# A change to a kernel

A Trainium2 kernel in raw Bass. Each change is traced through the code before it is run; then its result is given, and at the end why.

## The inputs

From the reference program:

~~~python
D_MODEL = 1024
BATCH = 1
SEQ = 512
DEPTH = 2
GRID_W = 64
CTX_LEN = 256
N_MIXERS = 2
N_FNET_LAYERS = (DEPTH + 1) // 2
N_RWKV_LAYERS = DEPTH // 2
N_VRES_LAYERS = N_RWKV_LAYERS - 1
FNET_GROUPS = 4
FNET_GROUP_DIM = D_MODEL // FNET_GROUPS
HEAD_SIZE = 64
N_HEADS = D_MODEL // HEAD_SIZE
D_DECAY_LORA = 64
D_AAA_LORA = 64
D_MV_LORA = 32
D_GATE_LORA = 128
N_DIRS = 2
N_EXPERTS = 16
D_EXPERT = 1024
CAPACITY_FACTOR = 2
NORM_EPS = 1e-6
LNX_EPS = 64e-5
HEAD_DIM = 64
N_GROUP_HEADS = 4
GROUP_WIDTH = N_GROUP_HEADS * HEAD_DIM
MIX_WIDTH = 4 * GROUP_WIDTH
MLA_Q_RANK = 256
MLA_KV_RANK = 128
MLA_NOPE = 64
MLA_ROPE = 32
MLA_V = 64
SWA_KV_HEADS = 2
SWA_WINDOW = 128
IDX_HEADS = 8
IDX_DIM = 32
DSA_TOPK = 256
FOX_HEADS = 4
D_FF = 4 * D_MODEL
ROPE_THETA = 10000.0
Q_BLOCK = 128
EPS = 1e-6
IN_WIDTH = sum(IN_SPLITS)
_drawn_inputs = setup_inputs
def setup_inputs(seed=0):
    out = dict(first_inputs(seed))
    for name, value in second_inputs(seed + 1).items():
        if name != "x":
            out[name + "_2"] = value
    return out
def setup_inputs(seed=0):
    import zlib
    import numpy as np
    out = dict(_drawn_inputs(seed))
    spreads = {}
    factors = {'ada_b': 3.033,
     'fnet_bo': 7.535,
     'rw_w1': 3.38,
     'rw_w2': 3.361,
     'rw_lnx_b': 8.0,
     'mla_q_norm_2': 8.0,
     'mla_kv_norm_2': 5.794,
     'swa_sinks_2': 8.0,
     'fox_b_f_2': 3.88}
    for name, (base, spread) in spreads.items():
        noise = np.random.default_rng([zlib.crc32(name.encode()), seed]).standard_normal(out[name].shape)
        drawn = base * np.exp(spread * noise) if base else spread * noise
        out[name] = __import__('jax').numpy.asarray(drawn.astype(out[name].dtype))
    for name, factor in factors.items():
        out[name] = (out[name] * factor).astype(out[name].dtype)
    return out
~~~

## The kernel

This version passes the check below. Parts that the changes do not touch are left out, as marked.

~~~python
import concourse.bass as bass
from concourse import mybir
from contextlib import ExitStack, contextmanager
import math
import numpy as np
D = 1024
KT = D // 128
NX, NC = 512, 256
NE = 16
CAPX, CAPC = 2 * NX // NE, 2 * NC // NE
FILL = CAPX + CAPC
HALF = 512
RING = 3
# ... lines 14 to 17 left out
CH, GC = 64, 4
NCH, NCX = (NX + NC) // CH, NX // CH
# ... lines 20 to 26 left out
for _name, _w in [("c", 16), ("ada_b", 96), ("norm_g", 32), ("fnet_bo", 8), ("final_g", 8), ("mix", 48),
                  ("rwp", 81), ("router", 256), ("layer2", 54), ("final2", 8)]:
# ... lines 29 to 33 left out
for _name, _w in [("ident", 128), ("ones", 128), ("headones", 128), ("iota_row", CAPX), ("rows", 6),
                  ("chunk", 780), ("level", 12 * CH), ("strict", 2 * CH), ("incl", 2 * CH),
                   ("eye2", CH)]:
    TAB1[_name] = (_n, _n + _w)
# ... lines 38 to 41 left out
for _name, _w in [("cos64", 512), ("sin64", 512), ("cos32", 512), ("sin32", 512), ("rot64", 128), ("rot32", 128),
                  ("causal", 896), ("hide", 256), ("upto", 896)]:
    TAB2[_name] = (_n, _n + _w)
# ... lines 45 to 48 left out
for _name, _w in [("C", 2 * 129), ("S", 2 * 128), ("cx", 2 * 257), ("cc", 129), ("sx", 2 * 255), ("sc", 127), ("alt", 386), ("w128", 1024)]:
    FN[_name] = (_n, _n + _w)
# ... lines 51 to 58 left out
RK_PE, RK_DVE, RK_ACT, RK_POOL = [], [], [], []
for _d in range(2):
    _a = 1 - _d
    _z = [("z", _a, _j) for _j in range(1, 12)]
    RK_PE += [("vt", 0), ("vt", 1)] if _d == 0 else []
    RK_PE += [("x0", _d, 0), ("pre", _a, 0), ("pre", _a, 1), ("x0", _d, 1), ("x0", _d, 2)]
    RK_PE += [("mv", _d, _b) for _b in range(3)] + [("kn", 0), ("kn", 1)] * _d
    for _l in range(1, 6):
        RK_PE += [("T", _d, _l, _b) for _b in range(3)]
# ... lines 68 to 77 stand in the diff
    for _l in range(1, 6):
        for _b in range(3):
            RK_DVE += [("XX", _d, _l, _b)] + [_z.pop(0) for _ in range(min(1, len(_z)))]
        RK_DVE += {1: [("scan", _a)] + [("kkn",)] * _d, 2: [("kdk", _a), ("bdk", _a), ("ksm", _a)] + [("yn",)] * _d,
# ... lines 82 to 118 stand in the diff
        RK_FREE[_name] = {_b: [(_e, _s, _was - _before) for _e, _s in _steps] for _b in RK_READ[_name] if _b in _last
                          for _was, _steps in [_last[_b]]}
        for _b, _steps in RK_READ[_name].items():
            _last[_b] = (_before, _steps)
def rk_count(order, p, name):
    return p * len(order) + (len(order) + place_in(order, name))
# ... lines 125 to 131 left out
AT_PE += _index(2, 0) + [("x", "bk")] + _index(2, 1) + [("rot", "akr"), ("x", "bq0"), ("rot", "bk")] + _index(3, 0)
# ... lines 133 to 142 left out
AT_DVE += _index(1, 0) + _index(1, 1) + [("u", "akr")] + _index(2, 0) + [("u", "bk")] + _index(2, 1) + [("r", "akr"), ("nrm",)]
AT_DVE += [("u", "bq0"), ("r", "bk")] + _index(3, 0) + [("u", "qr0"), ("u", "qr1"), ("r", "bq0"), ("u", "bq1")] + _index(3, 1)
# ... lines 145 to 156 left out
AT_BANK, AT_FREE = {}, {}
_read = {}
for _j, _name in enumerate(AT_PE):
    _k = _name[0]
    _b = {"L": _name[-1], "T": 4 + _name[-1] % 2 if _k == "T" else 0, "A": 6, "OT": 7}.get(_k, _j % 8)
# ... lines 162 to 164 left out
    if _name in (("uq", 2), ("uq", 3)):
# ... lines 166 to 173 left out
        self.order, self.last = order, 0
    def next(self, *name):
        at = place_in(self.order, name)
        n, self.last = at - self.last, at
        assert n > 0, name
        return n
    def one(self, *name):
        n = self.next(*name)
        assert n == 1, name
        return n
    def rest(self):
        n, self.last = len(self.order) - self.last, 0
# ... lines 186 to 232 left out
        self.bank, self.width = 0, 8
# ... lines 234 to 237 left out
    def next(self, name):
        self.t[name].n += 1
        return self.t[name].at()
    def first_bank(self):
        self.bank = 0
# ... lines 243 to 267 left out
        first = {k: t.n for k, t in self.t.items()}
# ... lines 269 to 279 left out
def build(nc, slabs_d, vecs_d, tabs1_d, tabs2_d, aux_d, lora_d, x_d, ctx_d, out_d, kv_d):
# ... lines 281 to 285 left out
    with stack:
        def sb(name, shape):
# ... lines 288 to 299 left out
        P = [stack.enter_context(nc.psum_tensor(f"bank{i}", [128, 512], f32)) for i in range(8)]
        slab_loaded = [sem(f"slab_loaded{s}") for s in range(2 * RING)]
        at_pe, at_dve, at_act, pe_steps = (sem(n) for n in ("at_pe", "at_dve", "at_act", "pe_steps"))
        rk_pe, rk_dve, rk_act, rk_pool = (sem(n) for n in ("rk_pe", "rk_dve", "rk_act", "rk_pool"))
# ... lines 304 to 313 left out
        class K:
            wrong = set()
            banks = P
# ... lines 317 to 414 left out
        vtile, o = cut(work, o, 768), o + 768
# ... lines 416 to 429 left out
        NT, MT = [], []
        for names in (NT, MT, NT, MT):
            names.append(cut(work, o, NCH, CH))
            o += 768
        T = MT
        bd, o = cut(work, o, 768), o + 768
        kd, o = cut(work, o, 768), o + 768
# ... lines 437 to 440 left out
        XX, o = cut(work, o, 2, NCH, CH), o + 2 * 768
        NL, o = cut(work, o, NCH, CH), o + 768
        WU, o = cut(work, o, NCH, 2 * CH), o + 2 * 768
        Vt, o = cut(work, o, NCH, CH), o + 768
        kn, o = cut(work, o, 768), o + 768
        ksum, o = cut(work, o, NX), o + NX
        ksr, o = cut(work, o, NX), o + NX
        bonus, o = cut(work, o, NX), o + NX
        assert o <= rw0 + 2 * KT * 768 + 3 * 768, o
        X, XT = XX[:, 0, :, :], XX[:, 1, :, :]
        lw65, Lx65, Rev65 = (z.rearrange("p (c n) -> p c n", c=NCH) for z in (lw, Lx, Rev))
        hxf, hcf, rcf = flat(hx), flat(hc), flat(resc)
        E0 = ADA_SLABS + FNET_SLABS + LATE_SLABS + NE * EXPERT_SLABS + LATEST_SLABS
        ring_a, ring_b = (flat(ring[(E0 + q) % RING]) for q in (5, 6))
        BK, AM, QB, QK = [], [], [], []
        for z in (hxf, ring_a):
            o = 0
            for names, *shape in ((BK, NCH, 2 * CH), (AM, NCH, 2 * CH), (QB, NCX, CH), (QK, NCX, CH)):
                names.append(cut(z, o, *shape))
# ... lines 460 to 465 stand in the diff
        for z in (hcf, rcf):
            At.append(z[:, 0:768].rearrange("p (c n) -> p c n", c=NCH))
            Bc.append(z[:, 768:1536].rearrange("p (c n) -> p c n", c=NCH))
            Rt.append(z[:, 1536:2048].rearrange("p (c n) -> p c n", c=NCX))
        eye2 = tab("eye2")
# ... lines 471 to 481 left out
        S, o = cut(work, o, HEADS, NX), o + HEADS * NX
# ... lines 483 to 531 left out
        OT = hx
# ... lines 533 to 555 left out
        def ex_count(order, l, i, name, first=0):
# ... lines 557 to 575 left out
        CHUNKED = "p (c n) -> p c n"
        def rk_done(engine, p, *name):
            order = {"pe": RK_PE, "dve": RK_DVE, "act": RK_ACT, "pool": RK_POOL}[engine]
            return {"pe": rk_pe, "dve": rk_dve, "act": rk_act, "pool": rk_pool}[engine], rk_count(order, p, name)
        def rk_bank(*name):
            return P[list(RK_READ[name])[0]]
        block = stack.enter_context(nc.Block())
        @block.sync
        def _(sp):
# ... lines 585 to 588 left out
            def load(n, first=None):
                sp.dma_start(flat(ring[n % RING]), slabs_d[n] if first is None else slabs_d[first]).then_inc(slab_loaded[n % RING], 16)
# ... lines 591 to 597 left out
            def experts(l, first, apart):
                ahead = RING if l == 0 else 2 * RING
                others = {1: ("act", "g0"), 3: ("dve", "hid0"), 5: ("act", "g1"), 7: ("dve", "hid1"), 10: ("dve", "ys0"), 11: ("dve", "ys1")}
# ... lines 601 to 642 left out
            def load_values(p):
                sp.dma_start(vtile, kv_d[1, p]).then_inc(v_loaded, 16)
# ... lines 645 to 649 left out
            with sp.Fori(0, KT) as p:
                sp.wait_ge(*rk_done("dve", p, "ksr"))
                load_keys(p + 1)
                sp.wait_ge(*rk_done("dve", p, "res"))
                load_gate(p)
                sp.wait_ge(*rk_done("dve", p, "bonus"))
# ... lines 656 to 667 left out
        def _(pe):
# ... lines 669 to 762 left out
            for pair in range(2):
                for i, (src, at, n, part, _) in enumerate(FN_TILES):
# ... lines 765 to 768 left out
                    for q in range(2):
                        for k in range(2):
                            kt = 4 * pair + 2 * q + k
# ... lines 772 to 822 left out
            def moe(l, ctx):
# ... lines 824 to 889 left out
                with me.loop("expert_ctx" if ctx else "expert", NE // 2) as i:
# ... lines 891 to 986 left out
                    for half in range(2):
# ... lines 988 to 990 left out
                        if ctx:
                            ba, bb = bank(f"sc{half}a"), bank(f"sc{half}b")
# ... lines 993 to 1038 left out
                            results += 1
                            evicted[b] = results
                    if k < KT - 1:
                        m.then_inc(mix_used, 1)
                if what != "r":
                    pe.drain().then_inc(slab_used, 1)
# ... lines 1045 to 1056 stand in the diff
                         if not (front and (step[0] in ("bonus", "res") or engine == "act" and step in RK_ACT[:RK_ACT.index(("pw", 0))])) and not (back and step[0] != "z")]
                for engine in ("dve", "act", "pool"):
                    order = {"dve": RK_DVE, "act": RK_ACT, "pool": RK_POOL}[engine]
                    last = max(((-step[1], place_in(order, step[2:])) for step in list(after) + freed if step[0] == engine), default=None)
                    if last:
                        pe.wait_ge(*rk_done(engine, p + last[0], *order[last[1] - 1]))
                pe.sem_inc(pe_steps)
                return [P[b] for b in RK_READ[name]]
            def chunks(b):
                return range(GC * b, GC * b + GC)
            def first_levels(p, d, *groups):
                for b in groups:
                    out, = banks(p, "x0", d, b, after=[("pool", 0, "nl", d, 0, b)])
                    for q, c in enumerate(chunks(b)):
                        m = turn2(out[:, q * CH:(q + 1) * CH], NL[:, c, :])
                    m.then_inc(rk_pe, rk.one("x0", d, b))
            def turned_values(p):
                pe.wait_ge(v_loaded, p * 16 + 16)
# ... lines 1075 to 1081 stand in the diff
                    pe.wait_ge(k_loaded, p * 32 + 64)
                for h, (at, n) in enumerate(((NC, NX), (0, NC))):
                    outw, outa = banks(p, "pre", d, h)
                    pe.matmul(outw[:, 0:n], wa2[two[d], 0:128], HW[two[d], at:at + n], start=True, stop=True)
                    pe.matmul(outa[:, 0:n], wa2[two[1 - d], 128:256], HA[two[1 - d], at:at + n], start=True, stop=True).then_inc(rk_pe, rk.next("pre", d, h))
            def key_sums(p):
                for h, (at, n) in enumerate(((0, NC), (NC, NX))):
                    out, = banks(p, "kn", h, after=[("act", 0, "kq")])
                    mm(out[:, 0:n], headones, kn[:, at:at + n], 0, 1).then_inc(rk_pe, rk.next("kn", h))
            def head_sums(p, name, x, engine, step):
                out, = banks(p, name, after=[(engine, 0) + step])
                mm(out[:, :], headones, x, 0, 1).then_inc(rk_pe, rk.next(name))
            def gate_product(p):
                pe.wait_ge(g_loaded, p * 16 + 16)
                out, = banks(p, "gate", after=[("act", 0, "var")])
                mm(out[:, :], g2p, HG, 0, 1).then_inc(rk_pe, rk.next("gate"))
            def values_in(p, d):
# ... lines 1099 to 1105 stand in the diff
                    out, = banks(p, "T", d, l, b, after=[("pool", 0, "nl", d, l, b), ("dve", 0, "XX", d, l - 1, b) if l > 1 else ("dve", 0, "x0", d, b)])
                    for q, c in enumerate(chunks(b)):
                        m = heads2(out[:, q * CH:(q + 1) * CH], NL[:, c, :], X[:, c, :])
                    m.then_inc(rk_pe, rk.one("T", d, l, b))
            def level_x(p, d, l, b):
                out, = banks(p, "XX", d, l, b, after=[("act", 0, "T", d, l, b)])
                for q, c in enumerate(chunks(b)):
                    if l < 5:
                        heads2(out[:, q * CH:(q + 1) * CH], XT[:, c, :], T[d][:, c, :])
                    m = heads2(out[:, 256 + q * CH:256 + (q + 1) * CH], T[d][:, c, :], XT[:, c, :])
# ... lines 1116 to 1174 stand in the diff
                    if d == 0:
                        turned_values(p)
                    first_levels(p, d, 0)
                    lora_products(p, a)
                    first_levels(p, d, 1, 2)
# ... lines 1180 to 1182 left out
                    for l in range(1, 6):
                        level_t(p, d, l)
                        for b in range(3):
                            level_x(p, d, l, b)
                            if 3 * l + b < NCH + 2:
                                chain(p, a, 3 * l + b - 2)
                        if (d, l) == (1, 1):
                            head_sums(p, "var", sqs, "act", ("sq",))
                            head_sums(p, "bonus", ksr, "dve", ("ksr",))
                        if (d, l) == (1, 2):
                            gate_product(p)
                    scores(p, a, 0)
                    inverse_times(p, d, 0)
                    turned_keys(p, a, 0)
                    scores(p, a, 1)
                    inverse_times(p, d, 1)
                    inverse_times(p, d, 2)
# ... lines 1200 to 1210 stand in the diff
            for j in range(1, NCH):
                chain(KT, 1, j)
            head_sums(KT, "mean", Y, "dve", ("yf", 1))
            head_sums(KT, "var", sqs, "act", ("sq",))
            gate_product(KT)
            pe.wait_ge(*rk_done("dve", KT, "res"))
# ... lines 1217 to 1225 left out
            def at_ready(l, *name, after=()):
                for engine, order in (("dve", AT_DVE), ("act", AT_ACT)):
                    last = max((place_in(order, step[1:]) for step in list(after) + AT_FREE.get(name, []) if step[0] == engine), default=0)
                    if last:
                        pe.wait_ge(*at_done(engine, l, *order[last - 1]))
# ... lines 1231 to 1235 left out
            with me.loop("layer", 2) as l:
# ... lines 1237 to 1268 left out
                def logits(u, pair):
# ... lines 1270 to 1272 left out
                    outs = []
# ... lines 1274 to 1288 left out
                def turned(u, h):
# ... lines 1290 to 1294 left out
                    m.then_inc(at_pe, ak.one("T", u, h))
                def times_values(u, h):
# ... lines 1297 to 1300 left out
                    vt, vc = values(v, h)
# ... lines 1302 to 1420 left out
                def block_of(n, a, sums, b, ready=None, turned=None, made=None, between=None, last=True):
# ... lines 1422 to 1454 left out
                    term("p3", sums[3], b["b22"]).then_inc(ff_pe, 1)
# ... lines 1456 to 1479 left out
        def _(act):
# ... lines 1481 to 1528 left out
            def moe(l, ctx):
# ... lines 1530 to 1548 left out
                with me.loop("expert_ctx" if ctx else "expert", NE // 2) as i:
# ... lines 1550 to 1555 left out
                    def turned(h):
                        act.wait_ge(ex_filled, ex_pe(l, i, f"T{h}"))
# ... lines 1558 to 1599 left out
            rk = Steps(RK_ACT)
            ONE = lambda z, n=GC: z.rearrange(CHUNKED, c=n)
            def copied(p, dst, src, *name):
                act.wait_ge(*rk_done("pe", p, *({"nt": "sb"}.get(name[0], name[0]),) + name[1:]))
                act.activation(dst, src, ACT.Copy).then_inc(rk_act, rk.next(*name))
            def turned_values(p):
                copied(p, Vt[:, 0:8, :], ONE(rk_bank("vt", 0)[:, :], 8), "vt", 0)
                copied(p, Vt[:, 8:NCH, :], ONE(rk_bank("vt", 1)[:, 0:256]), "vt", 1)
            def squared_keys(p):
                act.wait_ge(k_loaded, p * 32 + 64)
                act.activation(kn, ktile, ACT.Square, scale=pp[:, 4:5]).then_inc(rk_act, rk.next("kq"))
            def sigmoids(p, d):
                act.wait_ge(*(rk_done("dve", p, "pp") if d == 0 else rk_done("dve", p - 1, "kds", 0)))
                for h, (names, lo, hi) in enumerate(((("pw", "pa"), GC, NCH), (("pwc", "pac"), 0, GC))):
                    n = (hi - lo) * CH
                    act.wait_ge(*rk_done("pe", p, "pre", d, h))
# ... lines 1616 to 1621 stand in the diff
                act.wait_ge(*rk_done("pe", p, *name))
                act.activation(dst, bank, ACT.Ln, bias=bias, scale=scale).then_inc(rk_act, rk.next(*name))
            def key_logs(p):
                logs(p, kn[:, 0:NC], rk_bank("kn", 0)[:, 0:NC], eps[:, 0:1], 1.0, "kn", 0)
                logs(p, kn[:, NC:768], rk_bank("kn", 1)[:, :], eps[:, 0:1], 1.0, "kn", 1)
            def key_roots(p):
                act.wait_ge(*rk_done("act", p, "kn", 1))
                act.activation(kn, kn, ACT.Exp, scale=-0.5).then_inc(rk_act, rk.next("kr"))
            def variance_logs(p):
                logs(p, sqs, rk_bank("var")[:, :], eps[:, 1:2], 1.0 / CH, "var")
            def variance_roots(p):
                act.wait_ge(*rk_done("act", p, "var"))
                act.activation(sqs, sqs, ACT.Exp, scale=-0.5).then_inc(rk_act, rk.next("rs"))
            def squares(p):
                act.wait_ge(*rk_done("dve", p, "cen"))
                act.activation(sqs, Yc, ACT.Square).then_inc(rk_act, rk.next("sq"))
# ... lines 1638 to 1640 left out
            def decays(p, d):
# ... lines 1642 to 1644 left out
                act.activation(Ex.rearrange(CHUNKED, c=NCX), incl[:, GC:NCH, :], ACT.Exp, scale=DECAY)
                act.activation(ETa[d].unsqueeze(2), Lx65[:, :, 64:65], ACT.Exp, scale=DECAY)
                act.activation(E3.rearrange(CHUNKED, c=NCH), incl, ACT.Exp, scale=-DECAY).then_inc(rk_act, rk.next("exps", d))
            def score_copy(p, d, b):
                if b:
                    act.wait_ge(*rk_done("pe", p, "sb", d, b))
# ... lines 1651 to 1662 stand in the diff
            for b in range(3):
                score_copy(-1, 0, b)
                key_copies(-1, 0, b)
            assert rk.rest() == 0
            for p in range(KT):
                for d in range(2):
                    a = 1 - d
                    if d == 0:
                        turned_values(p)
                    sigmoids(p, a)
                    if d == 1:
# ... lines 1674 to 1679 stand in the diff
                        if l == 1 and d == 1:
                            key_logs(p)
                            variance_logs(p)
                            key_roots(p)
                            variance_roots(p)
# ... lines 1685 to 1714 left out
            with me.loop("layer", 2) as l:
# ... lines 1716 to 1720 left out
                def copied(dst, src, *name, scale=1.0):
                    act.wait_ge(*at_done("pe", l, *name))
                    act.activation(dst, src, ACT.Copy, scale=scale).then_inc(at_act, ak.one(*name))
# ... lines 1724 to 1748 left out
                def weights_back(u, h):
# ... lines 1750 to 1752 left out
                    act.wait_ge(*at_done("pe", l, "T", u, h))
                    act.activation(copied_to, at_bank("T", u, h)[:, 0:n], ACT.Copy).then_inc(at_act, ak.one("pt", u, h))
# ... lines 1755 to 1831 left out
        def _(v):
# ... lines 1833 to 1845 left out
            def bc(x, *shape):
# ... lines 1847 to 1919 left out
            for f in range(KT):
                for part in range(2):
                    v.wait_ge(filled, me.next("filled"))
                    b = me.next_bank()
                    for res, n, j, at in ((resx, NX, 0, 0), (resc, NC, 1, (257, 255)[part])):
                        half = n // 2
                        first, last = res[:, f, part:half + 1 - part], res[:, f, n - 1:half:-1]
# ... lines 1927 to 1934 left out
            def moe(l, ctx):
# ... lines 1936 to 1957 left out
                af, am = aff[:, 0:tiles, :], amax[:, 0:tiles]
# ... lines 1959 to 2065 left out
            def shifted(k):
                dxg, dc = diffs[k % 2][:, NC:NC + NX].rearrange("p (r c) -> p r c", c=64), diffs[k % 2][:, 0:NC]
                g = hxg[:, k, :, :]
                src, dst, edge = [
# ... lines 2070 to 2120 left out
            def first_levels(p, d):
                for b in range(3):
                    v.wait_ge(*rk_done("pe", p, "x0", d, b))
                    v.tensor_tensor(X[:, GC * b:GC * b + GC, :], rk_bank("x0", d, b)[:, 0:256].rearrange(CHUNKED, c=GC),
                                    bc(eye2.unsqueeze(1), 128, GC, CH), ALU.add).then_inc(rk_dve, rk.one("x0", d, b))
            def level(p, d, l, b):
                v.wait_ge(*rk_done("pe", p, "XX", d, l, b))
                p4 = rk_bank("XX", d, l, b)[:, :].rearrange("p (x c n) -> p x c n", x=2, c=GC)
                cs_ = slice(GC * b, GC * b + GC)
                if l < 5:
                    v.tensor_tensor(XX[:, :, cs_, :], XX[:, :, cs_, :], p4, ALU.add).then_inc(rk_dve, rk.one("XX", d, l, b))
                else:
                    v.tensor_tensor(XT[:, cs_, :], XT[:, cs_, :], p4[:, 1, :, :], ALU.add).then_inc(rk_dve, rk.one("XX", d, l, b))
            def chain(p, d, j):
                v.wait_ge(*rk_done("pe", p, "z", d, j))
                if j < NCH - 1:
                    c = CHAIN[d][j]
                    v.scalar_tensor_tensor(Z[d], rk_bank("z", d, j)[:, 0:CH], ETd[d][:, c:c + 1], Bc[d][:, c, :], ALU.mult, ALU.add).then_inc(rk_dve, rk.next("z", d, j))
                else:
                    v.tensor_tensor(Y, Y, P[7][:, :], ALU.add).then_inc(rk_dve, rk.next("yf", d))
            def scan(p, d):
                v.wait_ge(*rk_done("act", p, "pac", d))
# ... lines 2143 to 2147 left out
            def normed_keys(p):
                v.wait_ge(*rk_done("act", p, "kr"))
                v.scalar_tensor_tensor(kn, ktile, column(4), kn, ALU.mult, ALU.mult).then_inc(rk_dve, rk.next("kkn"))
            def raw_keys(p, d):
                v.wait_ge(*rk_done("act", p, "ka", d))
                v.tensor_tensor(kd, kd, ktile, ALU.mult).then_inc(rk_dve, rk.next("kdk", d))
                v.wait_ge(*rk_done("dve", p if d == 0 else p - 1, "kkn"))
                v.tensor_tensor(bd, bd, kn, ALU.mult).then_inc(rk_dve, rk.one("bdk", d))
                v.wait_ge(*rk_done("dve", p, "kdk", d))
                if d == 0:
                    v.tensor_copy(ksum, kd[:, NC:768]).then_inc(rk_dve, rk.one("ksm", d))
                else:
                    v.tensor_tensor(ksum, ksum, kd[:, NC:768], ALU.add).then_inc(rk_dve, rk.one("ksm", d))
            def decayed_queries(p, d):
                v.wait_ge(*rk_done("act", p, "exps", d))
                v.scalar_tensor_tensor(ar[d][:, :, 0:CH], kn.rearrange(CHUNKED, c=NCH), -1.0, lw65[:, :, 1:65], ALU.mult, ALU.mult).then_inc(rk_dve, rk.next("ara", d))
                v.tensor_tensor(ar[d][:, GC:NCH, CH:128], r_of(p + 2 if d == 0 else p + 1).rearrange(CHUNKED, c=NCX), Ex.rearrange(CHUNKED, c=NCX), ALU.mult).then_inc(rk_dve, rk.one("arr", d))
            def decayed_keys(p, d):
                v.wait_ge(*rk_done("dve", p, "ksm", d))
                v.tensor_tensor(bd, bd, E3, ALU.mult).then_inc(rk_dve, rk.next("bds", d))
                v.tensor_tensor(kd, kd, E3, ALU.mult).then_inc(rk_dve, rk.one("kds", d))
            def weighted_keys(p):
                v.scalar_tensor_tensor(ksr, ksum, column(6), r_of(p + 1), ALU.mult, ALU.mult).then_inc(rk_dve, rk.one("ksr"))
            def masked_scores(p, d, b):
                cs_, xb = slice(GC * b, GC * b + GC), slice(GC * b - GC, GC * b)
                incl_d = bc(tab("incl")[:, d * CH:(d + 1) * CH].unsqueeze(1), 128, GC, CH)
                v.wait_ge(*rk_done("pe", p, "sk", d, b))
                p3 = rk_bank("sk", d, b)[:, :].rearrange(CHUNKED, c=GC)
                if b:
                    v.tensor_tensor(QK[d][:, xb, :], p3[:, :, CH:128], incl_d, ALU.mult)
                v.tensor_tensor(MT[d][:, cs_, :], p3[:, :, 0:CH], bc(tab("strict")[:, d * CH:(d + 1) * CH].unsqueeze(1), 128, GC, CH), ALU.mult).then_inc(rk_dve, rk.next("mt", d, b))
            def centred(p):
                v.wait_ge(*rk_done("pe", p, "mean"))
                v.scalar_tensor_tensor(Yc, rk_bank("mean")[:, :], -1.0 / CH, Y, ALU.mult, ALU.add).then_inc(rk_dve, rk.next("cen"))
# ... lines 2182 to 2184 left out
            def with_bonus(p):
                v.wait_ge(*rk_done("act", p, "aff"))
                v.tensor_tensor(Yc, Yc, bonus, ALU.add).then_inc(rk_dve, rk.next("res1"))
            def gated(p):
                v.wait_ge(*rk_done("pe", p, "gate"))
                v.wait_ge(*rk_done("dve", p, "res1"))
                v.tensor_tensor(r_of(p), Yc, rk_bank("gate")[:, :], ALU.mult).then_inc(rk_dve, rk.next("res"))
# ... lines 2192 to 2210 stand in the diff
                    else:
                        v.tensor_tensor(y, y, p2, ALU.add).then_inc(rk_dve, rk.one("y", d, b))
            def first_state(p, d):
                v.wait_ge(*rk_done("dve", p, "bc", d, 2))
                v.tensor_copy(Z[d], Bc[d][:, CHAIN[d][0], :]).then_inc(rk_dve, rk.one("zi", d))
            v.wait_ge(k_loaded, 32)
            for z in (Y, Rx[:, 0, :], lnx, lnxn, pp, bonus, lw, Yc, sqs, Zs, ETs):
# ... lines 2218 to 2230 left out
            for p in range(KT):
                for d in range(2):
# ... lines 2233 to 2237 left out
                    for l in range(1, 6):
                        for b in range(3):
                            level(p, d, l, b)
                            if 3 * l + b < NCH + 2:
# ... lines 2242 to 2258 left out
                                weighted_keys(p)
                    if d == 1:
                        gated(p)
                        bonuses(p)
                    masked_scores(p, a, 0)
# ... lines 2264 to 2273 stand in the diff
                chain(KT, 1, j)
            centred(KT)
            normed(KT)
            with_bonus(KT)
            gated(KT)
# ... lines 2279 to 2292 left out
            with me.loop("layer", 2) as l:
                ak = Steps(AT_DVE)
                def taken(name, step):
                    dst, j, d, scale = TURN[name]
                    v.wait_ge(*at_done("pe", l, *step))
                    for out, factor in ((dst[:, j, :], tab2(f"cos{d}")), (sines[TURNED.index(name) % 3], tab2(f"sin{d}"))):
                        if scale is None:
# ... lines 2300 to 2335 left out
                def rows_out(u):
# ... lines 2337 to 2343 left out
                    v.tensor_tensor(rowsO.rearrange("p (h n) -> p h n", h=HEADS), at_bank("A", u)[:, 0:256].rearrange("p (h n) -> p h n", h=HEADS),
                                    bc(sums[u % 2].unsqueeze(2), 128, HEADS, 64), ALU.mult).then_inc(at_dve, ak.one("ev", u))
# ... lines 2346 to 2446 left out
                def combined(n, behind):
# ... lines 2448 to 2458 left out
                    v.tensor_tensor(c12, u5, ff_result(n, "p3"), ALU.add).then_inc(ff_drained, 1)
# ... lines 2460 to 2487 left out
        def _(pool):
# ... lines 2489 to 2528 left out
            def masked_scores(p, d, b):
                xb = slice(GC * b - GC, GC * b)
                pool.wait_ge(*rk_done("act", p, "nt", d, b))
# ... lines 2532 to 2538 left out
            for p in range(KT):
                for d in range(2):
                    for l in range(6):
                        mask = levels[:, d, l, :].unsqueeze(1).to_broadcast([128, GC, CH])
                        for b in range(3):
                            cs_ = slice(GC * b, GC * b + GC)
                            before = p - 1 if d == 0 else p
                            if l == 0:
                                pool.wait_ge(*rk_done("act", before, "wu", 1 - d, b))
                                pool.wait_ge(*rk_done("act", before, "nt", d, b))
                            elif l == 1:
                                pool.wait_ge(*rk_done("dve", p, "x0", d, b))
                            else:
                                pool.wait_ge(*rk_done("act", p, "T", d, l - 1, b))
# ... lines 2553 to 2631 left out
    first = np.zeros((128, 4096))
# ... lines 2633 to 2641 left out
    for name, T, at in (("x", 512, 0), ("c", 256, 257)):
# ... lines 2643 to 2649 left out
def lay_out(i):
# ... lines 2651 to 2701 left out
    (acq, ackv, akr, bq, bk, bv, cq, ck, cv, cqi, cki, cw, dq, dk, dv, df) = cols
# ... lines 2703 to 2710 left out
    kv = np.concatenate([np.arange(128 * h, 128 * h + 64) for h in range(4)] + [np.arange(128 * h + 64, 128 * h + 128) for h in range(4)])
# ... lines 2712 to 2746 left out
def kernel(**inputs):
# ... lines 2748 to 2755 left out
    kv = nc.dram_tensor("kv", (2, KT + 1, 128, 768), _mybir.dt.float32, kind="Internal").ap()
# ... lines 2757 to 2759 left out
~~~

## The check

Each version is built for the chip and then run in the instruction-level simulator with its race detector on. The run must end, and the outputs must be finite and agree with the reference within bounds. A version can fail by a data race, a semaphore race, a deadlock, NaN or inf, wrong values, a read of memory that it has not written, or a refusal by the build. The simulator fills memory that was never written with NaN and refuses most reads of bytes that still belong to an earlier tile.

## Change 1, to the kernel above

~~~diff
--- before.py
+++ after.py
@@ -68,10 +68,10 @@
         for _b in range(3):
             RK_PE += [("XX", _d, _l, _b)] + [_z.pop(0) for _ in range(min(1, len(_z)))]
         RK_PE += {1: [("var",), ("bonus",)], 2: [("gate",)]}.get(_l, []) * _d
-    RK_PE += [("sb", _a, 0), ("sk", _a, 0), ("wu", _d, 0), ("bk", _a, 0), ("am", _a, 0), ("sb", _a, 1), ("sk", _a, 1)]
-    RK_PE += [("wu", _d, 1), ("wu", _d, 2)] + ([] if _d else [("mean",)]) + [("bk", _a, 1), ("am", _a, 1)]
-    RK_PE += [("ar", _d, 0), ("bc", _d, 0), ("sb", _a, 2), ("sk", _a, 2), ("ar", _d, 1), ("bc", _d, 1), ("y", _d, 1)]
-    RK_PE += [("bk", _a, 2), ("am", _a, 2), ("ar", _d, 2), ("bc", _d, 2), ("y", _d, 2)]
+    RK_PE += [("sb", _a, 0), ("sk", _a, 0), ("wu", _d, 0), ("ba", _a, 0), ("kt", _a, 0), ("sb", _a, 1), ("sk", _a, 1)]
+    RK_PE += [("wu", _d, 1), ("wu", _d, 2)] + ([] if _d else [("mean",)]) + [("ba", _a, 1), ("kt", _a, 1)]
+    RK_PE += [("ar", _d, 0), ("kv", _d, 0), ("sb", _a, 2), ("sk", _a, 2), ("bc", _d, 0), ("ar", _d, 1), ("kv", _d, 1)]
+    RK_PE += [("ba", _a, 2), ("kt", _a, 2), ("bc", _d, 1), ("y", _d, 1), ("kv", _d, 2), ("ar", _d, 2), ("bc", _d, 2), ("y", _d, 2)]
     RK_DVE += [("pp",)] if _d else []
     RK_DVE += [("et", _d)] + [("x0", _d, _b) for _b in range(3)]
     _z = [("z", _a, _j) for _j in range(1, 11)] + [("yf", _a)]
@@ -82,37 +82,48 @@
                    3: [("ara", _a), ("arr", _a)],
                    4: [("bds", _a), ("kds", _a)] + ([("res1",), ("lnx",)] if _d else [("ksr",)]),
                    5: [("res",), ("bonus",)] * _d + [("mt", _a, 0)]}[_l]
-    RK_DVE += [("mt", _a, 1)] + ([] if _d else [("cen",)]) + [("ar", _d, 0), ("bc", _d, 0), ("mt", _a, 2)]
+    RK_DVE += [("mt", _a, 1)] + ([] if _d else [("cen",)]) + [("ar", _d, 0), ("mt", _a, 2), ("bc", _d, 0)]
     RK_DVE += [("ar", _d, 1), ("bc", _d, 1), ("y", _d, 1), ("ar", _d, 2), ("bc", _d, 2), ("y", _d, 2), ("zi", _d)]
     RK_ACT += [] if _d else [("vt", 0), ("vt", 1)]
-    RK_ACT += [("pw", _a), ("pa", _a), ("pwc", _a), ("pac", _a), ("ka", _a)] + [("kq",)] * _d
-    RK_ACT += [("mv", _d, _b) for _b in range(3)]
+    RK_ACT += [("pw", _a), ("pa", _a), ("pwc", _a), ("pac", _a)] + [("kq",)] * _d
+    RK_ACT += [("mv", _d, _b) for _b in range(3)] + [("ka", _a)]
     for _l in range(1, 6):
         RK_ACT += [("T", _d, _l, _b) for _b in range(3)]
         RK_ACT += {1: [("kn", 0), ("kn", 1), ("var",), ("kr",), ("rs",)] * _d, 2: [("exps", _a)], 3: [("aff",)] * _d}.get(_l, [])
-    RK_ACT += [("nt", _a, 0), ("wu", _d, 0), ("bk", _a, 0), ("am", _a, 0), ("nt", _a, 1), ("wu", _d, 1), ("wu", _d, 2)]
-    RK_ACT += [("bk", _a, 1), ("am", _a, 1)] + ([] if _d else [("sq",)]) + [("nt", _a, 2), ("bk", _a, 2), ("am", _a, 2)]
+    RK_ACT += [("nt", _a, 0), ("wu", _d, 0), ("ba", _a, 0), ("kt", _a, 0), ("nt", _a, 1), ("wu", _d, 1), ("wu", _d, 2)]
+    RK_ACT += [("ba", _a, 1), ("kt", _a, 1)] + ([] if _d else [("sq",)]) + [("nt", _a, 2), ("ba", _a, 2), ("kt", _a, 2)]
     RK_POOL += [("nl", _d, _l, _b) for _l in range(6) for _b in range(3)] + [("qm", _a, 1), ("qm", _a, 2)]
 RK_READ = {}
 _xx, _t, _a4 = 0, 0, 0
 for _name in RK_PE:
     _k, _rest = _name[0], _name[1:]
     if _k == "pre":
-        RK_READ[_name] = {(4, 2)[_rest[1]]: [("act", (("pw", "pwc")[_rest[1]], _rest[0]))],
-                          (5, 3)[_rest[1]]: [("act", (("pa", "pac")[_rest[1]], _rest[0]))]}
-    elif _k in ("x0", "XX", "ar", "bc", "y"):
+        RK_READ[_name] = {(6, 4)[_rest[1]]: [("act", (("pw", "pwc")[_rest[1]], _rest[0]))],
+                          (7, 5)[_rest[1]]: [("act", (("pa", "pac")[_rest[1]], _rest[0]))]}
+    elif _k in ("x0", "XX"):
         RK_READ[_name] = {_xx % 2: [("dve", _name)]}
         _xx += 1
-    elif _k in ("mv", "T", "wu"):
+    elif _k in ("mv", "T"):
         RK_READ[_name] = {2 + _t % 2: [("act", _name)]}
         _t += 1
     elif _k == "z":
-        RK_READ[_name] = {6: [("dve", _name)]} if _rest[1] < 11 else {7: [("dve", ("yf", _rest[0]))]}
+        RK_READ[_name] = {6: [("dve", _name)]} if _rest[1] < 11 else {}
+        if _rest[1] == GC:
+            RK_READ[_name][7] = [("dve", ("yf", _rest[0]))]
+    elif _k in ("vt", "kn", "var", "bonus", "gate"):
+        RK_READ[_name] = {4 + _a4 % 2: {"gate": [("dve", ("res",))], "bonus": [("dve", ("bonus",))]}.get(_k, [("act", _name)])}
+        _a4 += 1
+    elif _k == "mean":
+        RK_READ[_name] = {0: [("dve", ("cen",))]}
+    elif _k == "kv":
+        RK_READ[_name] = {(1, 3, 4)[_rest[1]]: [("dve", ("bc",) + _rest)]}
+        if _rest[1]:
+            RK_READ[_name][(None, 2, 5)[_rest[1]]] = [("dve", ("y",) + _rest)]
+    elif _k in ("bc", "y"):
+        RK_READ[_name] = {}
     else:
-        RK_READ[_name] = {4 + _a4 % 2: {
-            "sb": [("act", ("nt",) + _rest)], "sk": [("dve", ("mt",) + _rest)],
-            "mean": [("dve", ("cen",))], "gate": [("dve", ("res",))], "bonus": [("dve", ("bonus",))]}.get(_k, [("act", _name)])}
-        _a4 += 1
+        _bank = {"sb": (4, 4, 4), "sk": (5, 5, 5), "ba": (6, 6, 6), "kt": (7, 7, 7), "wu": (2, 3, 2), "ar": (0, 0, 1)}[_k][_rest[1]]
+        RK_READ[_name] = {_bank: {"sb": [("act", ("nt",) + _rest)], "sk": [("dve", ("mt",) + _rest)], "ar": [("dve", _name)]}.get(_k, [("act", _name)])}
 RK_FREE, _last = {}, {}
 for _before in (1, 0):
     for _name in RK_PE:
@@ -460,6 +471,7 @@
                 o += math.prod(shape)
         ar = [cut(ring_b, at, NCH, 2 * CH) for at in (0, 1536)]
         E3 = ring_b[:, 3072:3840]
+        BA = [z[:, 0:2 * NCH * 2 * CH].rearrange("p (h c n) -> p h c n", h=2, c=NCH)[:, :, :, 0:CH] for z in (hxf, ring_a)]
         Z = [Zs[:, d * CH:(d + 1) * CH] for d in range(2)]
         ETd, ETa = ([ETs[:, (2 * q + d) * NCH:(2 * q + d + 1) * NCH] for d in range(2)] for q in range(2))
         At, Bc, Rt = [], [], []
@@ -1045,12 +1057,12 @@
             pe.wait_ge(mix_drained, results)
             two = (slice(0, 64), slice(64, 128))
             rk = Steps(RK_PE)
-            def heads2(out, lhsT, rhs, k=0, n=1):
-                for r in two:
-                    m = pe.matmul(out[r], lhsT[r], rhs[r], start=(k == 0), stop=(k == n - 1))
+            def heads2(out, lhsT, rhs, first=True, last=True, across=False):
+                for r, other in (two, two[::-1]):
+                    m = pe.matmul(out[other if across else r], lhsT[r], rhs[r], start=first, stop=last)
                 return m
-            def turn2(out, in_):
-                return heads2(out, in_, eye2)
+            def turn2(out, in_, across=False):
+                return heads2(out, in_, eye2, across=across)
             def banks(p, *name, after=()):
                 front, back = isinstance(p, int) and p < 0, isinstance(p, int) and p == KT
                 freed = [(engine, before) + step for steps in RK_FREE[name].values() for engine, step, before in steps
@@ -1075,7 +1087,7 @@
                 for h, cc in enumerate((range(0, 8), range(8, NCH))):
                     out, = banks(p, "vt", h)
                     for q, c in enumerate(cc):
-                        m = turn2(out[:, q * CH:(q + 1) * CH], vtile[:, c * CH:(c + 1) * CH])
+                        m = turn2(out[:, q * CH:(q + 1) * CH], vtile[:, c * CH:(c + 1) * CH], across=True)
                     m.then_inc(rk_pe, rk.one("vt", h))
             def lora_products(p, d):
                 if d == 0:
@@ -1099,7 +1111,7 @@
                 for b in range(3):
                     out, = banks(p, "mv", d, b, after=[("act", 0, "vt", 1), ("dve", 1 - d, "mt", d, b)])
                     for q, c in enumerate(chunks(b)):
-                        m = heads2(out[:, q * CH:(q + 1) * CH], MT[d][:, c, :], Vt[:, c, :])
+                        m = heads2(out[:, q * CH:(q + 1) * CH], MT[d][:, c, :], Vt[:, c, :], across=True)
                     m.then_inc(rk_pe, rk.one("mv", d, b))
             def level_t(p, d, l):
                 for b in range(3):
@@ -1116,59 +1128,81 @@
                 m.then_inc(rk_pe, rk.one("XX", d, l, b))
             def chain(p, d, j):
                 c = CHAIN[d][j]
-                out, = banks(p, "z", d, j, after=[("dve", d, "zi", d) if j == 1 else ("dve", 0, "z", d, j - 1)]
+                out = banks(p, "z", d, j, after=[("dve", d, "zi", d) if j == 1 else ("dve", 0, "z", d, j - 1)]
                              + [("dve", d, "yf", 1 - d)] * (j == GC))
                 if c >= GC:
                     m = heads2(P[7][:, CH * (c - GC):CH * (c - GC + 1)], Z[d], Rt[d][:, c - GC, :])
                 if j < NCH - 1:
-                    m = heads2(out[:, 0:CH], At[d][:, c, :], Z[d])
+                    m = heads2(out[0][:, 0:CH], At[d][:, c, :], Z[d])
                 m.then_inc(rk_pe, rk.next("z", d, j))
             def scores(p, d, b):
                 n = 2 * CH if b else CH
-                for name, src in (("sb", bd), ("sk", kd)):
-                    out, = banks(p, name, d, b, after=[("dve", 0, "kds", d)])
-                    for q, c in enumerate(chunks(b)):
-                        m = heads2(out[:, q * 128:q * 128 + n], src[:, c * CH:(c + 1) * CH], ar[d][:, c, 0:n])
-                    m.then_inc(rk_pe, rk.next(name, d, b))
+                outb, = banks(p, "sb", d, b, after=[("dve", 0, "kds", d)])
+                outk, = banks(p, "sk", d, b)
+                for q, c in enumerate(chunks(b)):
+                    mb = heads2(outb[:, q * 128:q * 128 + n], bd[:, c * CH:(c + 1) * CH], ar[d][:, c, 0:n])
+                    mk = heads2(outk[:, q * 128:q * 128 + n], kd[:, c * CH:(c + 1) * CH], ar[d][:, c, 0:n], across=True)
+                mb.then_inc(rk_pe, rk.next("sb", d, b))
+                mk.then_inc(rk_pe, rk.one("sk", d, b))
             def turned_keys(p, d, b):
-                out, = banks(p, "bk", d, b)
+                outb, = banks(p, "ba", d, b)
+                outk, = banks(p, "kt", d, b)
                 for q, c in enumerate(chunks(b)):
-                    for h, src in enumerate((bd, kd)):
-                        m = turn2(out[:, q * 128 + h * CH:q * 128 + (h + 1) * CH], src[:, c * CH:(c + 1) * CH])
-                m.then_inc(rk_pe, rk.next("bk", d, b))
-                out, = banks(p, "am", d, b)
-                for q, c in enumerate(chunks(b)):
-                    m = turn2(out[:, q * CH:(q + 1) * CH], ar[d][:, c, 0:CH])
-                m.then_inc(rk_pe, rk.next("am", d, b))
+                    turn2(outb[:, q * CH:(q + 1) * CH], bd[:, c * CH:(c + 1) * CH])
+                    turn2(outk[:, q * CH:(q + 1) * CH], kd[:, c * CH:(c + 1) * CH], across=True)
+                    m = turn2(outb[:, 256 + q * CH:256 + (q + 1) * CH], ar[d][:, c, 0:CH])
+                m.then_inc(rk_pe, rk.next("ba", d, b) + rk.one("kt", d, b))
             def inverse_times(p, d, b):
                 out, = banks(p, "wu", d, b, after=[("dve", 0, "XX", d, 5, b), ("act", 0, "mv", d, b)])
                 for q, c in enumerate(chunks(b)):
                     m = heads2(out[:, q * 128:(q + 1) * 128], XT[:, c, :], AM[d][:, c, :])
                 m.then_inc(rk_pe, rk.one("wu", d, b))
-            def chunk_matrices(p, d, b):
+            def other_term(outs, d, b, q, part):
+                c = GC * b + q
+                if part == 0:
+                    return heads2(outs[0][:, q * CH:(q + 1) * CH], BK[d][:, c, CH:128], Vt[:, c, :], first=q == 0, last=False, across=True)
+                return heads2(outs[1][:, q * CH:(q + 1) * CH], Vt[:, c, :], QK[d][:, c - GC, :], first=q == 0, last=False, across=True)
+            def chunk_products(p, d, b, beside=None):
                 out, = banks(p, "ar", d, b, after=[("act", 0, "wu", d, b)] + [("pool", 1 - d, "qm", d, b)] * (b > 0))
+                if beside is not None:
+                    others = banks(p, "kv", d, beside)
                 for q, c in enumerate(chunks(b)):
                     m = heads2(out[:, q * 128:q * 128 + CH], WU[:, c, 0:CH], BK[d][:, c, 0:CH])
+                    if beside is not None:
+                        mo = other_term(others, d, beside, q, 0)
                     if b:
                         m = heads2(out[:, q * 128 + CH:(q + 1) * 128], WU[:, c, 0:CH], QB[d][:, c - GC, :])
+                        if beside is not None:
+                            mo = other_term(others, d, beside, q, 1)
                 m.then_inc(rk_pe, rk.one("ar", d, b))
-                out, = banks(p, "bc", d, b)
+                if beside is not None:
+                    mo.then_inc(rk_pe, rk.one("kv", d, beside))
+            def chunk_sums(p, d, b, beside=None):
+                outs = [P[n] for n in RK_READ["kv", d, b]]
+                pe.wait_ge(*rk_done("pe", p, "kv", d, b))
+                if beside is not None:
+                    others = banks(p, "kv", d, beside)
                 for q, c in enumerate(chunks(b)):
-                    heads2(out[:, q * CH:(q + 1) * CH], BK[d][:, c, 0:CH], WU[:, c, CH:128], 0, 2)
-                    m = heads2(out[:, q * CH:(q + 1) * CH], BK[d][:, c, CH:128], Vt[:, c, :], 1, 2)
+                    m = heads2(outs[0][:, q * CH:(q + 1) * CH], BK[d][:, c, 0:CH], WU[:, c, CH:128], first=False, last=q == GC - 1)
+                    if beside is not None:
+                        other_term(others, d, beside, q, 0)
                 m.then_inc(rk_pe, rk.one("bc", d, b))
                 if b:
-                    out, = banks(p, "y", d, b)
                     for q, c in enumerate(chunks(b)):
-                        heads2(out[:, q * CH:(q + 1) * CH], WU[:, c, CH:128], QB[d][:, c - GC, :], 0, 2)
-                        m = heads2(out[:, q * CH:(q + 1) * CH], Vt[:, c, :], QK[d][:, c - GC, :], 1, 2)
+                        m = heads2(outs[1][:, q * CH:(q + 1) * CH], WU[:, c, CH:128], QB[d][:, c - GC, :], first=False, last=q == GC - 1)
+                        if beside is not None:
+                            mo = other_term(others, d, beside, q, 1)
                     m.then_inc(rk_pe, rk.one("y", d, b))
+                    if beside is not None:
+                        mo.then_inc(rk_pe, rk.one("kv", d, beside))
             lora_products(-1, 0)
             key_sums(-1)
             for b in range(3):
                 scores(-1, 0, b)
                 turned_keys(-1, 0, b)
             pe.drain().then_inc(rk_pe, rk.rest())
+            pe.wait_ge(*rk_done("act", -1, *RK_ACT[-1]))
+            pe.wait_ge(*rk_done("dve", -1, *RK_DVE[-1]))
             for p in range(KT):
                 for d in range(2):
                     a = 1 - d
@@ -1200,11 +1234,14 @@
                     if d == 0:
                         head_sums(p, "mean", Y, "dve", ("yf", 1))
                     turned_keys(p, a, 1)
-                    chunk_matrices(p, d, 0)
+                    chunk_products(p, d, 0, beside=0)
                     scores(p, a, 2)
-                    chunk_matrices(p, d, 1)
+                    chunk_sums(p, d, 0)
+                    chunk_products(p, d, 1, beside=1)
                     turned_keys(p, a, 2)
-                    chunk_matrices(p, d, 2)
+                    chunk_sums(p, d, 1, beside=2)
+                    chunk_products(p, d, 2)
+                    chunk_sums(p, d, 2)
                 assert rk.rest() == 0
             pe.wait_ge(*rk_done("dve", KT - 1, *RK_DVE[-1]))
             pe.wait_ge(*rk_done("act", KT - 1, *RK_ACT[-1]))
@@ -1616,6 +1653,7 @@
                     bw, ba = (P[b] for b in RK_READ["pre", d, h])
                     act.activation(lw65[:, lo:hi, 1:65], bw[:, 0:n].rearrange(CHUNKED, c=hi - lo), ACT.Sigmoid, bias=pp[:, d:d + 1]).then_inc(rk_act, rk.next(names[0], d))
                     act.activation(bd[:, lo * CH:hi * CH], ba[:, 0:n], ACT.Sigmoid, bias=pp[:, 2 + d:3 + d]).then_inc(rk_act, rk.next(names[1], d))
+            def key_factors(p, d):
                 act.wait_ge(*rk_done("act", p, "pac", d))
                 act.activation(kd, bd, ACT.Identity, bias=pp[:, 9:10], scale=pp[:, 5:6]).then_inc(rk_act, rk.next("ka", d))
             def logs(p, dst, bank, bias, scale, *name):
@@ -1651,12 +1689,13 @@
                     act.activation(QB[d][:, GC * b - GC:GC * b, :], ONE(rk_bank("sb", d, b)[:, :])[:, :, CH:128], ACT.Copy)
                 copied(p, NT[d][:, GC * b:GC * b + GC, :], ONE(rk_bank("sb", d, b)[:, :])[:, :, 0:CH], "nt", d, b)
             def key_copies(p, d, b):
-                copied(p, BK[d][:, GC * b:GC * b + GC, :], ONE(rk_bank("bk", d, b)[:, :]), "bk", d, b)
-                copied(p, AM[d][:, GC * b:GC * b + GC, 0:CH], ONE(rk_bank("am", d, b)[:, 0:256]), "am", d, b)
+                copied(p, BA[d][:, :, GC * b:GC * b + GC, :], rk_bank("ba", d, b)[:, :].rearrange("p (h c n) -> p h c n", h=2, c=GC), "ba", d, b)
+                copied(p, BK[d][:, GC * b:GC * b + GC, CH:128], ONE(rk_bank("kt", d, b)[:, 0:256]), "kt", d, b)
             def inverse_copy(p, d, b):
                 copied(p, WU[:, GC * b:GC * b + GC, :], ONE(rk_bank("wu", d, b)[:, :]), "wu", d, b)
             sigmoids(-1, 0)
             squared_keys(-1)
+            key_factors(-1, 0)
             key_logs(-1)
             key_roots(-1)
             decays(-1, 0)
@@ -1674,6 +1713,7 @@
                         squared_keys(p)
                     for b in range(3):
                         copied(p, AM[d][:, GC * b:GC * b + GC, CH:128], ONE(rk_bank("mv", d, b)[:, 0:256]), "mv", d, b)
+                    key_factors(p, a)
                     for l in range(1, 6):
                         for b in range(3):
                             copied(p, T[d][:, GC * b:GC * b + GC, :], ONE(rk_bank("T", d, l, b)[:, 0:256]), "T", d, l, b)
@@ -2192,19 +2232,21 @@
             def bonuses(p):
                 v.wait_ge(*rk_done("pe", p, "bonus"))
                 v.tensor_tensor(bonus, rk_bank("bonus")[:, :], vtile[:, NC:768], ALU.mult).then_inc(rk_dve, rk.one("bonus"))
-            def chunk_matrices(p, d, b):
+            def transitions(p, d, b):
                 cs_, xb = slice(GC * b, GC * b + GC), slice(GC * b - GC, GC * b)
                 v.wait_ge(*rk_done("pe", p, "ar", d, b))
                 p3 = rk_bank("ar", d, b)[:, :].rearrange(CHUNKED, c=GC)
                 if b:
                     v.tensor_tensor(Rt[d][:, xb, :], p3[:, :, CH:128], ar[d][:, cs_, CH:128], ALU.add)
                 v.tensor_tensor(At[d][:, cs_, :], p3[:, :, 0:CH], bc(eye2.unsqueeze(1), 128, GC, CH), ALU.add).then_inc(rk_dve, rk.one("ar", d, b))
+            def additions(p, d, b):
+                cs_ = slice(GC * b, GC * b + GC)
                 v.wait_ge(*rk_done("pe", p, "bc", d, b))
-                p3 = rk_bank("bc", d, b)[:, 0:256].rearrange(CHUNKED, c=GC)
+                p3 = rk_bank("kv", d, b)[:, 0:256].rearrange(CHUNKED, c=GC)
                 v.tensor_tensor(Bc[d][:, cs_, :], p3, bc(ETd[d][:, cs_].unsqueeze(2), 128, GC, CH), ALU.mult).then_inc(rk_dve, rk.one("bc", d, b))
                 if b:
                     v.wait_ge(*rk_done("pe", p, "y", d, b))
-                    p2 = rk_bank("y", d, b)[:, 0:256]
+                    p2 = P[list(RK_READ["kv", d, b])[1]][:, 0:256]
                     y = Y[:, 256 * (b - 1):256 * b]
                     if d == 0:
                         v.tensor_copy(y, p2).then_inc(rk_dve, rk.one("y", d, b))
@@ -2264,10 +2306,12 @@
                     masked_scores(p, a, 1)
                     if d == 0:
                         centred(p)
-                    chunk_matrices(p, d, 0)
+                    transitions(p, d, 0)
                     masked_scores(p, a, 2)
-                    chunk_matrices(p, d, 1)
-                    chunk_matrices(p, d, 2)
+                    additions(p, d, 0)
+                    for b in (1, 2):
+                        transitions(p, d, b)
+                        additions(p, d, b)
                     first_state(p, d)
                 assert rk.rest() == 0
             for j in range(1, NCH):
~~~

### Trace

1. The diff, in order.
- RK_PE: bk/am become ba/kt, "kv" is new, bc/y move. RK_DVE: mt 2 moves before bc 0. RK_ACT: ka moves behind mv.
- RK_READ: pre 0 on banks 6/7, pre 1 on 4/5; z step GC claims 7; vt/kn/var/bonus/gate alternate 4/5; mean on 0; kv on 1, then 3+2, then 4+5; sb 4, sk 5, ba 6, kt 7, wu 2/3/2, ar 0/0/1.
- BA is a joint view over BK and AM.
- PE: `across` swaps the output halves; scores, keys and products are interleaved; sums accumulate over kv; two waits follow the prologue drain.
- ACT: `key_factors` split off; one BA copy. DVE: `transitions` and `additions`.

2. Do the swapped halves agree? `vt` is across, so Vt[other] holds head r. `sk` is across, so MT and QK are swapped. `kt` is across, so BK[..., CH:128] is swapped. mv multiplies swapped MT by swapped Vt and writes across, which restores natural halves for AM. `other_term` multiplies swapped BK by swapped Vt, or swapped Vt by swapped QK, and writes across: natural again. `bonuses` reads vtile, not Vt. No printed consumer mixes halves.

3. Do row tiles collide? The Trainium skill's PSUM page says that different row tiles must not write one bank and quadrant together. A straight pair goes row 0 to partitions 0-63 and row 64 to 64-127; an across pair swaps these. Mixing both kinds in one bank would collide. scores puts straight in 4 and across in 5; turned_keys straight in 6, across in 7. The only bank with both kinds unread in between is a kv bank: `chunk_sums` adds straight products there, after `pe.wait_ge(*rk_done("pe", p, "kv", d, b))`. The kv increment sits on `mo`, its last matmul, and matmuls complete in order. Closed.

4. Do the accumulation flags work? For kv 1, q=0 has first=True in bank 3, clearing the bank for each 64-row half; q=1..3 have first=False, find clear bits and overwrite. chunk_sums then adds everywhere. Bank 2 behaves alike. The interleaved ar writes go to bank 0, outside this zero region. Only q=3 has last=True; that page says last_mm has no effect. kv 2 in 4/5 and ar 2 in 1 are likewise apart.

5. Do issue order and lists agree? The code runs scores 0, wu 0, ba/kt 0, scores 1, wu 1, wu 2, mean, ba/kt 1, ar 0+kv 0, scores 2, bc 0, ar 1+kv 1, ba/kt 2, bc 1, y 1, kv 2, ar 2, bc 2, y 2. RK_PE has exactly this. `rk.next("ba") + rk.one("kt")` increments once on the last matmul of both. In chunk_sums `m` keeps the bc matmul, while other_term's result is dropped in that loop. DVE runs mt 0, mt 1, cen, ar 0, mt 2, bc 0, ar 1, bc 1, y 1, ar 2, bc 2, y 2, zi: matches. ACT ends nt 2, ba 2, kt 2, so `assert rk.rest() == 0` holds.

6. Bank reuse. Each half uses 3 + 15 = 18 turns of 0/1 and 18 of 2/3, so both restart at the even bank. Bank 0: XX, mean (cen), ar 0, ar 1, x0 0. Bank 1: XX, kv 0 (bc 0), ar 2, x0 1. Banks 2/3: wu, then kv 1 (y 1, bc 1), then mv. Banks 4/5: pre 1 or kn/var/bonus/gate, then sb/sk, then kv 2 freed by nt 2 and mt 2. Bank 6: pre 0, z 1..10, ba. Bank 7: pre 0, chain steps 4..11, kt.

7. Does bank 7 lose its guard, since z 11 now claims nothing? z GC=4 waits for pre's `pa` and records yf as reader; steps 5..11 follow in PE order, and no other user lies between. kt then waits for yf. At j=11 `out` is [] and `out[0]` is not evaluated. At j=4 `out[0]` is bank 6. Closed.

8. Does the prologue hang on a new free? pre(0, 1) now inherits kv(0, 2): DVE y 0 2 and bc 0 2, which the front filter keeps. These precede ("pp",) in RK_DVE, and the DVE increment for pp at p=-1 covers them; ACT's sigmoids wait for that same pp before consuming pre, so it cannot depend on pre. ba inherits z 10 and kt inherits yf, both in level 4 before kds, for which scores(-1) waited already. That kds, through ka and kkn, also lies after the real readers of pre and kn.

9. At p=0, vt 0 overwrites bank 4 last written by the prologue's sb 2. The two new waits, on the last ACT and DVE steps of -1, cover nt 2 and mt 2. The DVE target is zi 1 at -1, for which chain(0, 1, 1) already had to wait. After the loop, the KT filter drops all but z frees, and the retained waits on the last steps of KT-1 cover banks 4 to 7. var and gate share bank 4 there, and gate waits for act var.

10. Cycle inside a half? sk 2 needs mt 1; ba 2 needs ba 1; ACT's sq before nt 2 needs cen, which needs mean, earlier on PE. kv 2 needs nt 2 and mt 2, whose inputs were issued before it. ar 1 needs DVE ar 0. No edge runs forward.

11. Does late `ka` race? It reads bd and pp after mv and writes kd. DVE kdk and bdk wait for ka; DVE's next pp write follows kdk in its own order. Earlier PE reads of kd precede pre, which sigmoids awaited. The lines that write pp are left out.

12. BA: BK at 0..1535, AM at 1536..3071, so the h=2 view of 3072 picks BK[..., 0:64] and AM[..., 0:64]. The source 2x4x64 = 512 columns matches `outb`. kt fills BK's other half; mv fills AM's. PE reads BK, QK and Vt in other_term after its mv and wu waits, later in ACT order than kt; QK is covered by mv's mt wait.

13. Weighing: the riskiest access is the straight accumulation into a bank just written across; the wait on kv closes it. Reuse of banks 4/5 across the prologue is closed by the two added waits. What stays open is hidden code only. The forecast is that the run ends with correct values.

Verdict before the run: it passes the check (chance of passing: 85 in 100).

### Result

The version passed the check.

## Why change 1 passed

A near version failed with a data race:

~~~text
PsumBankConflict: PSUM bank conflict (core 0): PE WRITE(bank4) and the earlier Activation READ(bank4) both use PSUM bank 4, partitions 64-95, and nothing orders them: the earlier instruction is Activation instruction #298 and engine PE is only synchronized with Activation instructions through #296.
Prior Instruction I-21936 : ACT Activation wait:S[rk_pe]>=146 out=[dt.float32@work_set+7168:[[25344, 128], [1, 256]]] in=[dt.float32@bank4_set:[[512, 128], [128, 4], [1, 64]], 0, 1, 0] func=ActivationFunctionType.Copy  update:S[rk_act]++1
[cut]
~~~

From that version to this one:

~~~diff
--- before.py
+++ after.py
@@ -1202,4 +1202,6 @@
                 turned_keys(-1, 0, b)
             pe.drain().then_inc(rk_pe, rk.rest())
+            pe.wait_ge(*rk_done("act", -1, *RK_ACT[-1]))
+            pe.wait_ge(*rk_done("dve", -1, *RK_DVE[-1]))
             for p in range(KT):
                 for d in range(2):
~~~

The weak place is the first trip's "vt" 0, which rewrites bank 4. Under the new RK_READ the bank's previous user in the loop order is kv(1, 2), so RK_FREE gives "vt" 0 only a DVE step, ("bc", 1, 2). In later trips that is enough, because PE issued kv(1, 2) only after waiting for nt 2. The prologue issues no kv: its last use of bank 4 is scores(-1, 0, 2), read by ACT. `pe.wait_ge(*rk_done("act", -1, *RK_ACT[-1]))` supplies the missing edge; RK_ACT[-1] is ("kt", 0, 2), which follows nt 2.

The near version lacks exactly the two waits. Its message fits: the prior instruction waits for rk_pe >= 146, and counting RK_PE puts ("sb", 0, 2) at place 146, so #298 is the prologue's nt 2 copy. PE was synchronized only through #296, likely kt 1, awaited before kt 2. The PE write is likely "vt" 0: its first across matmul starts at partition 64.

The old kernel was protected because bank 4's predecessor was bk(0, 2), an ACT step after nt 2. The rule, ordering accesses by bank and quadrant, is in the message and in the Trainium skill's PSUM page, which says a TensorE write beside a ScalarE read raises PSUM_COLLISION; not run on a chip.

The trace in hindsight. The forecast was right. Step 9 decided it: it names "vt 0 overwrites bank 4 last written by the prologue's sb 2" and the two added waits, exactly what the near version lacked. Step 13 ranked this place second, behind the kv accumulation, for which no failing run is shown.

Recounted: 18 turns per bank pair in each half, 512 columns for the BA copy and the RK_PE order all hold. Step 7's and step 6's chain steps 4..11 on bank 7 rest on CHAIN, which is left out; step 8's pp increment and step 11's pp writers rest on left-out lines too, as does step 5 for ACT's order in the loop body. The pass settles these doubts for the simulator only.

To carry over. When banks are reassigned in a software-pipelined loop, check the first trip separately: a free step inherited from a product that the prologue never issues need not cover the prologue's real reader on another engine.
